# A change to a kernel

A Trainium2 kernel in raw Bass. Each change is traced through the code before it is run; then its result is given, and at the end why.

## The inputs

From the reference program:

~~~python
D_MODEL = 1024
BATCH = 1
SEQ = 512
DEPTH = 2
N_MEM = 256
HEAD_DIM = 64
MIX_WIDTH = 3 * D_MODEL // 4
MIX_HEADS = MIX_WIDTH // HEAD_DIM
MEM_HEADS = 4
MEM_WIDTH = MEM_HEADS * HEAD_DIM
NSA_KV_GROUPS = 4
NSA_GROUP_SIZE = MIX_HEADS // NSA_KV_GROUPS
KV_WIDTH = NSA_KV_GROUPS * HEAD_DIM
CMP_BLOCK = 32
CMP_STRIDE = 16
CMP_HIDDEN = 2 * HEAD_DIM
SEL_BLOCK = 64
SEL_TOPN = 16
WINDOW = 512
NSA_Q_BLOCK = 64
FORCE_SCORE = 1.0e4
NSA_IN = MIX_WIDTH + 6 * KV_WIDTH + 3 * MIX_HEADS + MEM_WIDTH
DECAY_LORA = 64
ICLR_LORA = 64
GATE_LORA = 160
RW_SHIFT = 3 * MIX_WIDTH + DECAY_LORA + ICLR_LORA + GATE_LORA
RW_IN = RW_SHIFT + MEM_WIDTH
GN_EPS = 64e-5
FFN_HIDDEN = -(-8 * D_MODEL // (3 * 256)) * 256
N_NSA = (DEPTH + 1) // 2
N_RWKV = DEPTH // 2
RMS_EPS = 1e-6
NEG_INF = -1e30
DEPTH_2 = 1
MEM_LEN = 256
D_MIX = D_MODEL
SSD_DIM = D_MIX // 2
SSD_HEAD_DIM = 64
SSD_HEADS = SSD_DIM // SSD_HEAD_DIM
SSD_GROUPS = 2
SSD_STATE = 64
CONV_K = 4
CHUNK = 128
SB_HEAD_DIM = 64
def setup_inputs(seed=0):
    out = dict(first_inputs(seed))
    for name, value in second_inputs(seed + 1).items():
        if name != "x":
            out[name + "_2"] = value
    return out
def setup_inputs(seed=0):
    import zlib
    import numpy as np
    out = dict(_drawn_inputs(seed))
    spreads = {}
    factors = {'norm_mem': 7.57,
     'rw_w2': 8.0,
     'rw_k_k': 2.924,
     'rw_lnx_b': 5.107,
     'norm_mix_g_2': 2.809,
     'conv_b_2': 4.397,
     'ssd_norm_g_2': 6.049,
     'sb_norm_g_2': 5.12,
     'norm_xa_g_2': 8.0,
     'norm_mem_g_2': 8.0,
     'norm_ff_g_2': 10.319,
     'final_g_2': 8.081}
    for name, (base, spread) in spreads.items():
        noise = np.random.default_rng([zlib.crc32(name.encode()), seed]).standard_normal(out[name].shape)
        drawn = base * np.exp(spread * noise) if base else spread * noise
        out[name] = __import__('jax').numpy.asarray(drawn.astype(out[name].dtype))
    for name, factor in factors.items():
        out[name] = (out[name] * factor).astype(out[name].dtype)
    return out
~~~

## The kernel

This version passes the check below. Parts that the changes do not touch are left out, as marked.

~~~python
import math
from contextlib import ExitStack
import numpy as np
import concourse.bass as bass
from concourse import mybir
F32 = mybir.dt.float32
F16 = mybir.dt.float16
BF16 = mybir.dt.bfloat16
ALU = mybir.AluOpType
ACT = mybir.ActivationFunctionType
AX = mybir.AxisListType
P = 128
D = 1024
KC = D // P
S = 512
TT = S // P
M = 256
HD = 64
# ... lines 19 to 21 left out
R1 = H1 // G1
MIX = H1 * HD
KV = G1 * HD
CB, CS = 32, 16
NCMP = (S - CB) // CS + 1
# ... lines 27 to 55 left out
NBANK = 4
# ... lines 57 to 67 left out
        self.sem, self.names = sem, names
# ... lines 69 to 72 left out
        self.n, self.bank, self.eng, self.order = n, n % NBANK, eng, order
        self.split = None
def block_stack(nc, a, out, upto=None):
    ctx = ExitStack()
    with ctx:
        def sb(name, shape, dt=F32):
            return ctx.enter_context(nc.sbuf_tensor(name, shape, dt))
        def sem(name):
            return ctx.enter_context(nc.semaphore(name))
# ... lines 82 to 84 left out
        hT = (h_hi, h_lo)
# ... lines 86 to 90 left out
        ident = sb("ident", [P, P])
# ... lines 92 to 111 left out
        rcol = sb("rcol", [P, 16])
# ... lines 113 to 120 left out
        gates = small[:, :, :].rearrange("p a b -> p (a b)")[:, 0:TT * 36].rearrange("p (t n) -> p t n", t=TT)
        banks = ctx.enter_context(nc.psum_tensor("banks", [P, 8, S], F32))
        bank = [banks[:, i, :] for i in range(8)]
        def blk(first, n=1, width=S):
            v = arena[:, first * S:first * S + n * width]
            return v.rearrange("p (n w) -> p n w", n=n)
        def parts(first, n, width=S):
            m = n * width // 2
            return tuple(arena[:, first * S + i * m:first * S + (i + 1) * m].bitcast(dt)
                         .rearrange("p (n w) -> p n w", n=n) for i, dt in enumerate((F16, BF16)))
# ... lines 131 to 133 left out
        acc_full = sem("acc_full")
        evac_v = sem("evac_v")
# ... lines 136 to 189 left out
        att_scores = sem("att_scores")
        att_max = sem("att_max")
        att_exp = sem("att_exp")
# ... lines 193 to 202 stand in the diff
        lora_in = sem("lora_in")
        rp_square = sem("rp_square")
        rp_sigma = sem("rp_sigma")
# ... lines 206 to 274 left out
        splits, units = [], []
# ... lines 276 to 296 left out
        def first():
# ... lines 298 to 366 left out
        POS = 256
# ... lines 368 to 375 left out
        def col(name, j, p0=0, p1=P):
# ... lines 377 to 384 left out
        x_tiles = [tile("va"[k % 2]) for k in range(KC // 2)]
        vec_tile = tile("v")
        x_tiles += [tile("va"[k % 2]) for k in range(KC // 2)]
# ... lines 388 to 390 left out
        def deferred(src, dst, gain, accs, n=S, k=KC, eps_col=0, rows=None, colr=None, gains=None):
# ... lines 392 to 409 left out
        def token_tile(w, c, width, h, tts, eng, k=KC):
            t = tile(eng)
            v = bank[t.bank][:, 0:len(tts) * width].rearrange("p (t w) -> p t w", t=len(tts))
            mm = [(v[:, i, :], [(h[b_][:, kk, tt * P:tt * P + P], w[a_][:, kk, c:c + width], w, kk) for kk in range(k)
                                for b_, a_ in ((0, "hi"), (0, "lo"), (1, "hi"))])
                  for i, tt in enumerate(tts)]
            until_tile(w, t)
            return t, mm, v
        hF = parts(36, KC)
        acc_a, acc_b = blk(52)[:, 0, :], blk(53)[:, 0, :]
        kmT = [blk(44 + 2 * l, 2, M) for l in range(2)]
# ... lines 421 to 427 stand in the diff
        nsa_jobs, cmp_jobs = [], []
        slopes = alibi_slopes(H1)
        pair = lambda h: (h // 6) * 3 + h % 3
        for gp in range(2):
            for r in range(3):
# ... lines 433 to 436 left out
                t, mm, v = feature_tile(w, 0, P, hT, "v")
# ... lines 438 to 449 left out
        mem_tiles = [tile("va"[k % 2]) for k in range(KC // 2)]
# ... lines 451 to 478 left out
        nsa_q, nsa_rest = nsa_jobs, []
        w = columns(wn, MIX + 6 * KV, 36)
        gate_job = token_tile(w, 0, 36, hT, range(TT), "v")
        for c0, dst in ((MIX + 2 * KV, ksT), (MIX + 4 * KV, kwT), (MIX + 6 * KV + 36, qmT)):
            w = columns(wn, c0, KV)
            for c in range(2):
                whole = dst is qmT
                t, mm, v = feature_tile(w, c * P, P, hT, "v")
                nsa_rest.append((t, mm, dst[:, c, :] if whole else [x[:, c, :] for x in dst], v, HD ** -0.5 if whole else 1.0))
# ... lines 488 to 495 stand in the diff
        kcb = blk(26)[:, 0, 0:2 * NCMP].rearrange("p (c n) -> p c n", c=2)
        kcb_parts = [blk(26)[:, 0, 64 + 32 * i:95 + 32 * i].bitcast(dt).rearrange("p (c n) -> p c n", c=2)
                     for i, dt in enumerate((F16, BF16))]
        vcb = blk(27)[0:NCMP, 0, 0:KV].rearrange("p (g d) -> p g d", g=G1)
        chid = blk(28)[:, 0, 0:248].rearrange("p (j n) -> p j n", j=2)
        ctmp = blk(28)[:, 0, 256:380]
        cmp_heads = [[6 * a_ + 3 * e + r for a_ in range(2) for r in range(3)] for e in range(2)]
        cmp_head = lambda x: cmp_heads[x // 6][x % 6]
        CU = blk(40, 3)[:, :, :].rearrange("p a w -> p (a w)")[:, 0:48 * NCMP].rearrange("p (x n) -> p x n", x=48)
        PTc = blk(28, 12)
# ... lines 506 to 512 stand in the diff
            k["s"] = [bank[2 * (n % 2) + w] for w in range(2)]
            k["P"] = [blk(pb[n % 4] + w)[:, 0, :] for w in range(2)]
            k["PT"] = [blk(ptb[n % 3] + w)[:, 0, :] for w in range(2)]
            k["st"] = stat[:, n % 3, :, :]
# ... lines 517 to 524 stand in the diff
        sides = [slice(0, HD), slice(HD, P)]
        for c in range(6):
            ob = bank[6 + c % 2]
            heads = [6 * (c // 3) + c % 3, 6 * (c // 3) + 3 + c % 3]
            for i in QORDER:
                for kind, (kT_, v_) in enumerate(((ksT, vs), (kwT, vw))):
                    N = (i + 1) * P
                    dd = dist[:, (TT - 1 - i) * P:S]
                    g0 = (1 + kind) * H1 + heads[0]
                    group((20, 22, 24, 6), (40, 42, 48), N=N, gates=[gates[:, i, g0 + 3 * w:g0 + 3 * w + 1] for w in range(2)],
                          first=([(ob[s_, :], vcb[:, h // R1, :], PTc[0:NCMP, h, :]) for h, s_ in zip(heads, sides)]
# ... lines 536 to 550 stand in the diff
                                 for hf in range(2)],
                          evac=(ob, 6 + c) if i == TT - 1 else None)
        mem_groups(0, qmT, (20, 22, 24, 6), (40, 42, 48), bank[6:8])
        att_stage["nsa"].append(len(groups))
        AHEAD_SCORES = 2
        def first_banks(name):
            for i in range(AHEAD_SCORES):
                groups[att_stage[name][0] + i]["s"] = [bank[4 + 2 * i + w] for w in range(2)]
        first_banks("nsa")
# ... lines 560 to 624 left out
        def out_pair(w_dram, pr):
            ts = [tile("v") for _ in range(2)]
            ps = [(summed_panel(min(4, FP - k0), out_rows(w_dram, pr, k0, min(4, FP - k0))), k0, min(4, FP - k0)) for k0 in range(0, FP, 4)]
            b_ = [6, 7, 4, 5] if pr % 2 else [(ts[0].n + i) % NBANK for i in range(4)]
# ... lines 629 to 738 left out
        mem2_tiles = [tile("va"[k % 2]) for k in range(KC // 2)]
# ... lines 740 to 751 left out
            t, mm, v = token_tile(w, 0, M, mn2, range(2), "va"[b % 2])
# ... lines 753 to 776 left out
        for c0, dst, sc in ((1288, q2, HD ** -0.5), (1800, k2, 1.0)):
# ... lines 778 to 781 left out
                gram_tiles = [tile("va"[i]) for i in range(2)]
# ... lines 783 to 790 left out
                t, mm, v = token_tile(w, 0, M, hT, range(2 * i, 2 * i + 2), "va"[i % 2])
# ... lines 792 to 824 left out
                t, mm, v = feature_tile(w, c * P, P, hF, "v")
                xq_jobs.append((t, mm, qx[:, 2 * b + c, :], v, P ** -0.5))
        att_stage["xa"] = [len(groups)]
# ... lines 828 to 834 stand in the diff
                      evac=(ob, h) if i2 == 1 else None)
        att_stage["xa"].append(len(groups))
        first_banks("xa")
        wxo_jobs = residual(a["w_xo_2"][0], hT, 4)
# ... lines 839 to 847 left out
        for pr in range(4):
# ... lines 849 to 852 left out
            b_ = [6, 7, 4, 5] if pr % 2 else [(ts[0].n + i) % NBANK for i in range(4)]
# ... lines 854 to 857 left out
        out_tiles = [(tile("va"[i // TT]), i % TT, i // TT) for i in range(2 * TT)]
# ... lines 859 to 937 left out
        def _(sp):
# ... lines 939 to 948 left out
            for tt in range(TT):
                read_out(sp, [t for t, tt_, _ in out_tiles if tt_ == tt])
                sp.dma_start(o[:, tt, :], out_sb[:, tt, :]).then_inc(out_sent, 16)
            sp.wait_ge(out_sent, 16 * TT)
        @block.gpsimd
        def _(pool):
# ... lines 955 to 990 left out
            for n, (t, _, dst, _, c) in enumerate(cmp_jobs):
                pool.wait_ge(evac_v, t.order + 1)
                p0 = POS + n // 2 * CS
# ... lines 994 to 1026 left out
                     pattern=[[P, TT], [-CS, NCMP]], channel_multiplier=1))
            fill(triu[:], 1.0, ([[1, P]], 0, -1, 0.0))
            link(ms(state[:], 0.0))
            pool.nop().then_inc(consts, 1)
            def attention(name):
# ... lines 1032 to 1037 stand in the diff
                        nc.gpsimd.tensor_scalar(p_, p_, g["st"][:, 3, 1:2], g["gates"][1], ALU.mult, ALU.mult).then_inc(att_weight_p, 1)
            attention("nsa")
            pool.wait_ge(att_max, 2 * att_stage["nsa"][1])
            link(ms(keep[:], 1.0))
            link(ms(keep[:, 0:S:CH], 0.0))
            link(nc.gpsimd.tensor_scalar(centre, eye2[:], -1.0 / HD, None, ALU.add))
            pool.nop().then_inc(consts, 1)
# ... lines 1045 to 1047 left out
            for c in range(NCH):
# ... lines 1049 to 1051 left out
                for l in range(6):
                    if l == NALT:
                        if c == 0:
                            for hf in range(2):
                                pool.wait_ge(att_hi, mem1[4 * hf + 3]["out0"] + 1)
                                nc.gpsimd.tensor_tensor(h_lo[:, 6 + hf, :], qm1[:, hf, :], h_hi[:, 6 + hf, :],
                                                        ALU.subtract).then_inc(att_out, 1)
# ... lines 1059 to 1136 left out
        def _(pe):
# ... lines 1138 to 1149 left out
            def products(t, sums, nm=None, between=None):
# ... lines 1151 to 1160 left out
                                pe.wait_ge(nm["sem"], nm["c"] + p[3] + 1)
                        last = mm(v, p[0], p[1], start=(i == 0), stop=(i == len(prods) - 1))
                last.then_inc(acc_full, 1)
            def turned(t, views):
# ... lines 1165 to 1167 left out
                last.then_inc(acc_full, 1)
# ... lines 1169 to 1185 left out
            def gemm_ahead(jobs, nm, ks=6, between=None):
                for cut in (slice(0, 3 * ks), slice(3 * ks, None)):
                    if cut.stop is None and between is not None:
                        row_sums(between)
                    for t, mm_, *_ in jobs:
# ... lines 1191 to 1196 left out
                                pe.wait_ge(nm["sem"], nm["c"] + p[3] + 1)
                            last = mm(v, p[0], p[1], start=p is prods[0], stop=p is prods[-1], skip_group_check=True)
                        if cut.stop is None:
                            last.then_inc(acc_full, 1)
# ... lines 1201 to 1213 left out
            def products_of(pr, l, before, root_of=None):
# ... lines 1215 to 1229 left out
                    for w, k0, kk in ps:
# ... lines 1231 to 1244 left out
                        if ends:
                            last.then_inc(pair_done if l == 2 else acc_full, 1)
                        product(w, w["summed"], 2, k0, kk, 2, x2, 1).then_inc(acc_full if ends and l < 2 else panel_read, 1)
                    for w, k0, kk in pr.get("rest", ()):
# ... lines 1249 to 1252 left out
                        for c, b in enumerate((x2, x3)):
# ... lines 1254 to 1257 left out
                            if ends:
                                last.then_inc(acc_full, 1)
# ... lines 1260 to 1276 left out
            def begun(job, name, np_, outs):
                t, sums_, _, v = job
                pe.wait_ge(att_exp, max(g["n"] for g in groups[0:att_stage[name][1]] if g["n"] % 2 == t.bank // 2) + 1)
# ... lines 1280 to 1284 left out
            def finished(job, np_):
# ... lines 1286 to 1288 left out
                    last = mm(v, p[0], p[1], start=False, stop=(i == len(rest) - 1), skip_group_check=True)
                last.then_inc(acc_full, 1)
            def attention(name, at=0, drain=[], busy={}):
# ... lines 1292 to 1312 stand in the diff
                    if g["first"] is not None:
                        for f_ in g["first"]:
                            mm(*f_, start=True, stop=False, **more)
                    nt = g["N"] // P
# ... lines 1317 to 1323 stand in the diff
                    last.then_inc(att_pv, 1)
# ... lines 1325 to 1331 stand in the diff
                        nc.tensor.transpose(bank[6][:, 0:P], ident[:], ident[:])
                    if i - TO_VALUES >= g0:
                        values(groups[i - TO_VALUES])
                    if g0 <= i - TO_TURN < g1:
                        turn(groups[i - TO_TURN])
# ... lines 1337 to 1358 left out
            for j in range(2):
# ... lines 1360 to 1366 left out
                last.then_inc(acc_full, 1)
            gemm(mem_jobs[0], mem_norm[0], mem_norm[0])
            gemm(mem_jobs[1], mem_norm[1])
            for j in range(2):
# ... lines 1371 to 1382 left out
                last.then_inc(acc_full, 1)
# ... lines 1384 to 1402 left out
            def first_scores():
                read_out(pe, jobs_of(nsa_jobs[0:-1]))
                pe.wait_ge(qk_lo, sum(isinstance(j[2], list) for j in nsa_jobs))
# ... lines 1406 to 1418 left out
            pe.wait_ge(att_out, groups[att_stage["nsa"][1] - 1]["out0"] + 1)
# ... lines 1420 to 1422 left out
            def block_products(st):
# ... lines 1424 to 1443 left out
                product(w["summed"], 1, t2, x1, 0, False).then_inc(acc_full, 1)
                product(w["summed"], 2, h2, x2, 1, False).then_inc(acc_full, 1)
# ... lines 1446 to 1472 left out
            def lora(j):
# ... lines 1474 to 1477 left out
                b_ = lambda n: bank[t[n].bank][:]
# ... lines 1479 to 1482 left out
            def mem_scores(g):
# ... lines 1484 to 1487 left out
                scored([(g["s"][w], u["q"], u["k"]) for w, u in enumerate(g["units"])]).then_inc(att_scores, 1)
            def mem_turn(g):
                n = g["n"]
                pe.wait_ge(att_weight, n + 1)
                pe.wait_ge(att_weight_p, n + 1)
                pe.wait_ge(att_copied, n)
                for w in range(2):
                    for t in range(2):
                        last = nc.tensor.transpose(bank[6][:, w * M + t * P:w * M + t * P + P], g["P"][w][:, t * P:t * P + P], ident[:])
                last.then_inc(att_turned, 1)
            def mem_values(g):
                n = g["n"]
                pe.wait_ge(att_copied, n + 1)
# ... lines 1501 to 1511 left out
            def rp_bonus(j):
                t = rp_tiles[j]["b"]
                if j == 4:
                    pe.wait_ge(att_copied, mem1[-1]["n"] + 1)
# ... lines 1516 to 1562 left out
            def tok(c, src, b_, turn=lambda hs: ident[hs, hs]):
                cs = slice(c * CH, c * CH + CH)
                small_mm(b_, lambda hs, j: src[hs, j, cs], lambda hs, j: turn(hs)).then_inc(rc_t, 1)
# ... lines 1566 to 1669 left out
            def ssd_tokens():
# ... lines 1671 to 1677 left out
                mm(bank[ac_tile.bank][:, 32:64], ones[:], small[:, 1, :], start=True, stop=True).then_inc(acc_full, 1)
                for g, t in enumerate(gram_tiles):
# ... lines 1680 to 1683 left out
                    last.then_inc(acc_full, 1)
# ... lines 1685 to 1725 left out
            def later(u):
                p, js = unit_pair(u)
                pe.wait_ge(sb_soft, u + 1)
                more = dict(start=False, stop=False, skip_group_check=True)
# ... lines 1730 to 1809 left out
            def turned_out(t, tt, kh):
# ... lines 1811 to 1813 left out
                last.then_inc(acc_full, 1)
# ... lines 1815 to 1823 left out
        def _(act):
# ... lines 1825 to 1827 left out
            def split_to(m):
                while at[0] <= m:
# ... lines 1830 to 1833 left out
                    else:
                        act.wait_ge(w_sum, w["nsum"] + (1 if w["sums"] == "first" else 3))
                    if w["opens"] and w["unit"]["n"] >= NSPLIT:
                        act.wait_ge(*units[w["unit"]["n"] - NSPLIT]["read"])
                    A(hi, raw, ACT.Copy).then_inc(split_hi, 1)
                    at[0] += 1
            def tile_in(t):
                if t.split is not None:
                    split_to(splits_until(t.split + AHEAD, t.split))
                act.wait_ge(acc_full, t.n + 1)
            def copy_out(t, dst, v, scale=1.0):
                tile_in(t)
                A(dst, v, ACT.Copy if isinstance(scale, float) else ACT.Identity, scale=scale).then_inc(evac_a, 1)
            nsquare = [0]
            def high(dn, k):
                if k == 0 and dn is n1a:
                    read_out(act, [vec_tile])
                A(dn["dst"][0][:, k, 0:dn["n"]], dn["src"][:, k, 0:dn["n"]], ACT.Identity, scale=dgain(dn, k)).then_inc(d_hi, 1)
# ... lines 1852 to 1862 left out
            def root(dn):
                act.wait_ge(d_part, dn["p"] + 1)
                n, nt, sc = dn["n"], dn["n"] // P, 1.0 / (dn["k"] * P)
# ... lines 1866 to 1898 left out
            def by_token(t, dst, v, tts, c0=0):
                tile_in(t)
                for i, tt in enumerate(tts):
                    last = A(dst[:, i, :], v[:, i, :], ACT.Identity, scale=rcol[:, c0 + tt:c0 + tt + 1])
                last.then_inc(evac_a, 1)
            def plain(jobs, then={}, n0=0):
# ... lines 1905 to 1911 stand in the diff
                    elif t.eng == "a":
                        by_token(t, dst, v, sc)
                    if i in then:
                        then[i]()
            def probs(g):
                n = g["n"]
                if n >= 4:
                    act.wait_ge(att_turned, n - 3)
                for w in range(2):
                    act.wait_ge(att_max, 2 * n + w + 1)
                    last = A(g["P"][w][:, 0:g["N"]], g["s"][w][:, 0:g["N"]], ACT.Exp, scale=-1.0,
                             bias=g["st"][:, 0, w:w + 1], accum_out=g["st"][:, 2, w:w + 1])
                last.then_inc(att_exp, 1)
            def attention(name, at=0):
# ... lines 1926 to 1935 stand in the diff
                    if g["evac"] is not None:
                        act.wait_ge(att_pv, g["n"] + 1)
                        A(h_hi[:, g["evac"][1], :], g["evac"][0][:], ACT.Copy).then_inc(att_hi, 1)
                for i in range(g0, g1 + TO_VALUES):
                    if g0 + at <= i < g1:
                        probs(groups[i])
                    if g0 <= i - TO_TURN < g1:
                        copy(groups[i - TO_TURN])
                    if i - TO_VALUES >= g0:
                        output(groups[i - TO_VALUES])
# ... lines 1946 to 1995 left out
            def gates_exp():
                act.wait_ge(gate_exp_in, 1)
                A(gates[:], gates[:], ACT.Exp, scale=-1.0).then_inc(gate_exp, 1)
# ... lines 1999 to 2001 left out
            def cmp_copies(xs):
                for x in xs[0::2]:
                    act.wait_ge(cmp_t, x + 1)
                    A(PTc[0:NCMP, cmp_head(x), :], bank[4 + x % 4][0:NCMP, :], ACT.Copy).then_inc(cmp_pt, 1)
            m = gate_job[0].split
# ... lines 2007 to 2013 stand in the diff
            def hidden(n):
                if n == 2:
                    act.wait_ge(q_lo, 3 * FP)
                act.wait_ge(hid_f32, n + 1)
                A(rest_in[0][n], up_b[n % 2], ACT.Copy).then_inc(hid_hi, 1)
            def pair_high(l, i):
                act.wait_ge(q_mix, l * FP + i + 1)
                A(pair_in[0][i], QB[i % 2][:, 0:NSET, :], ACT.Copy).then_inc(q_hi, 1)
            def swiglu_act(f, jw):
# ... lines 2023 to 2025 left out
                def term_f32(k):
# ... lines 2027 to 2029 left out
                    A(term_q[k % 2][:, 1:3, :], sets(xT[:, KP + k, :]), ACT.Identity, scale=dgain(nm, KP + k)).then_inc(term_in, 1)
                def term_high(k):
                    act.wait_ge(term_mix, KP * l + k + 1)
                    A(term[0][k], term_q[k % 2][:, 3:7, :], ACT.Copy).then_inc(term_hi, 1)
# ... lines 2034 to 2036 left out
                for g_, u_, e_, st, w in jobs:
                    t = g_[0]
                    split_to(split_ahead(w))
                    if st is not None:
                        act.wait_ge(first_done, st["first"])
                        if st["before"] is not None:
                            act.wait_ge(evac_v, st["before"]["ts"][1].order + 1)
                        A(term_t[:, 0:4:3, :], sets(bank[4]), ACT.Copy).then_inc(first_copied, 1)
# ... lines 2045 to 2072 left out
                for pr in pairs:
# ... lines 2074 to 2091 left out
                    act.wait_ge(first_done, pr["first"])
                    A(pair_t[:, 0:2, :], sets(bank[pr["banks"][0]][:]), ACT.Copy).then_inc(first_copied, 1)
# ... lines 2094 to 2137 left out
            def mem_copy(g):
                n = g["n"]
                act.wait_ge(att_turned, n + 1)
                if n - mem1[0]["n"] >= 2:
                    act.wait_ge(att_pv, n - 1)
                A(g["PTs"], bank[6], ACT.Copy).then_inc(att_copied, 1)
            def mem_probs(g):
                n = g["n"]
                if n - mem1[0]["n"] >= 3:
                    act.wait_ge(att_turned, n - 2)
# ... lines 2148 to 2192 left out
            for i, (t, _, dst, v, j, m) in enumerate(rw_jobs):
                if j is not None:
                    act.wait_ge(evac_v, t.order + 1)
                    A(dst, tzr[0:m, n % 2, :], ACT.Identity, scale=omu[0:m, j:j + 1]).then_inc(shifted, 1)
# ... lines 2197 to 2201 left out
            for c in range(2):
                A(h_hi[:, 6 + c, :], qm1[:, c, :], ACT.Copy).then_inc(att_hi, 1)
# ... lines 2204 to 2215 left out
            def gn_high(d):
                act.wait_ge(gn_out, d + 1)
                A(chunk(mix[0], d), chunk(rT, d), ACT.Copy).then_inc(mix_hi, 1)
            for c in range(NCH + 1):
# ... lines 2220 to 2222 left out
                if c:
                    act.wait_ge(rs_t, RS_T.at("u", c - 1))
                    A(Um, jn(bank[7][:, 0:384]), ACT.Copy).then_inc(rs_a, 1)
                if c == NCH:
                    break
                for nm_, dst, b_ in (("tokb", BT, 4), ("tokk", KT, 5), ("tokv", VT, 4)):
                    act.wait_ge(rc_t, RC_T.at(nm_, c))
                    A(dst[c % 2], jn(bank[b_][:, 0:384]), ACT.Copy).then_inc(rc_a, 1)
# ... lines 2231 to 2234 left out
                for l in range(1, 6):
                    for h in range(2):
                        act.wait_ge(rc_t, RC_T.at(f"y{l}{h}", c))
                        A(Ym[:, 3 * h:3 * h + 3, :], bank[h][:, 0:192].rearrange("p (j n) -> p j n", j=3),
                          ACT.Copy).then_inc(rc_a, 1)
# ... lines 2240 to 2244 left out
                    if j is not None:
                        act.wait_ge(gn_shift, j + 1)
                        A(gT[:, j, :], gT[:, j, :], ACT.Copy, scale=col("rw_lnx_w", j)).then_inc(gn_gain, 1)
# ... lines 2248 to 2262 left out
            A(rcol[:, 4:8], rcol[:, 4:8], ACT.Exp, scale=-0.5).then_inc(nf_root, 1)
# ... lines 2264 to 2269 left out
            for n, (t, _, dst, v, c) in enumerate(conv_jobs):
                split_to(splits_until(t.split + AHEAD, t.split))
                act.wait_ge(evac_v, t.order + 1)
                A(dst, tz2[:, n % 2, :], ACT.Identity, scale=col("conv_w_2", 18 + c), bias=col("conv_b_2", c)).then_inc(conv_a, 1)
# ... lines 2274 to 2323 left out
            for u in range(1, 4 * NP):
# ... lines 2325 to 2349 left out
                if u >= 14:
                    for k in range(2 * (u - 14), 2 * (u - 14) + 2):
                        act.wait_ge(ssd_scaled, k + 1)
                        A(h_hi[:, k, :], zT[:, k, :], ACT.Identity, scale=col("ssd_norm_g_2", k)).then_inc(ssd_cast, 1)
# ... lines 2354 to 2389 left out
            for pr in ff_pairs:
                for i in range(5):
# ... lines 2392 to 2394 left out
                    if i == 2:
                        if pr["n"]:
                            act.wait_ge(evac_v, ff_pairs[pr["n"] - 1]["ts"][1].order + 1)
                        act.wait_ge(first_done, pr["first"])
                        A(last_t[:, 0:2, :], sets(bank[pr["banks"][0]][:]), ACT.Copy).then_inc(first_copied, 1)
# ... lines 2400 to 2402 left out
            for t, tt, kh in out_tiles:
                if t.eng == "a":
                    tile_in(t)
                    A(out_sb[:, tt, kh * 512:kh * 512 + 512], bank[t.bank][:], ACT.Identity,
                      scale=rcol[:, tt:tt + 1]).then_inc(evac_a, 1)
        @block.vector
        def _(dve):
# ... lines 2410 to 2412 left out
            def split_to(m):
                while at[0] <= m:
# ... lines 2415 to 2426 left out
                    V.tensor_tensor(lo_, raw, hi, ALU.subtract).then_inc(split_lo, 1)
                    at[0] += 1
            def tile_in(t):
                if t.split is not None:
                    split_to(splits_until(t.split + AHEAD, t.split))
                dve.wait_ge(acc_full, t.n + 1)
# ... lines 2433 to 2438 left out
            def low(dn, k):
                n = dn["n"]
                dve.wait_ge(d_hi, dn["c"] + k + 1)
                V.scalar_tensor_tensor(dn["dst"][1][:, k, 0:n], dn["src"][:, k, 0:n], dgain(dn, k), dn["dst"][0][:, k, 0:n],
                                       ALU.mult, ALU.subtract).then_inc(d_lo, 1)
            def by_token(t, dst, v, tts, c0=0):
                tile_in(t)
# ... lines 2446 to 2451 stand in the diff
                    split_to(splits_until(t.split + AHEAD, t.split))
                    if isinstance(dst, list):
                        n = n0 if back is None else back[0] + 1
# ... lines 2455 to 2457 left out
                        V.scalar_tensor_tensor(tzs[:, n % 2, :], v, 1.0 / HS, rows, ALU.mult, ALU.mult).then_inc(evac_v, 1)
                        if back is not None:
                            qk_rest(*back)
# ... lines 2461 to 2467 stand in the diff
                    if back is not None and not isinstance(dst, list):
                        qk_rest(*back)
                        back = None
# ... lines 2471 to 2474 left out
            def qk_rest(n, dst, sc):
                dve.wait_ge(qk_hi, n + 1)
                V.scalar_tensor_tensor(dst[1], tzs[:, n % 2, :], sc, dst[0], ALU.mult, ALU.subtract).then_inc(qk_lo, 1)
# ... lines 2478 to 2496 left out
            def hidden(n):
                dve.wait_ge(hid_hi, n + 1)
                V.tensor_tensor(rest_in[1][n], up_b[n % 2], rest_in[0][n], ALU.subtract).then_inc(hid_lo, 1)
            def shape(g):
                n = g["n"]
                N = g["N"]
                dve.wait_ge(att_scores, n + 1)
                for w, u in enumerate(g["units"]):
                    V.tensor_tensor_reduce(g["s"][w][:, 0:N], g["s"][w][:, 0:N], u["D"], -u["slope"], 3.0e38,
                                           ALU.add, ALU.min, g["st"][:, 0, w:w + 1]).then_inc(att_max, 1)
            def attention(name, at=0):
                g0, g1 = att_stage[name]
                def weigh(g):
                    st = g["st"]
                    dve.wait_ge(att_exp, g["n"] + 1)
                    if g["n"] >= 3:
                        dve.wait_ge(att_weight_p, g["n"] - 2)
                    V.reciprocal(st[:, 3, :], st[:, 2, :]).then_inc(att_share, 1)
                    dve.wait_ge(att_share, g["n"] + 1)
# ... lines 2516 to 2529 stand in the diff
                        b_, c = g["evac"]
                        V.tensor_tensor(h_lo[:, c, :], b_[:], h_hi[:, c, :], ALU.subtract).then_inc(att_out, 1)
                for i in range(g0, g1 + TO_VALUES):
                    if g0 + at <= i < g1:
                        shape(groups[i])
                    if g0 <= i - 1 < g1:
                        weigh(groups[i - 1])
                    if g0 <= i - TO_TURN < g1:
                        copy(groups[i - TO_TURN])
# ... lines 2539 to 2610 left out
            V.tensor_tensor(kcb_parts[1], kcb[:], kcb_parts[0], ALU.subtract).then_inc(kcb_split, 1)
# ... lines 2612 to 2614 left out
            def gates_in():
                t, _, v = gate_job
                tile_in(t)
                V.tensor_tensor(gates[:], v, rcol[:, 0:TT].unsqueeze(2).broadcast_to([P, TT, 36]), ALU.mult).then_inc(evac_v, 1)
                dve.wait_ge(evac_v, t.order + 1)
                V.tensor_tensor(gates[:], gates[:], bcast[:, 0:36].unsqueeze(1).broadcast_to([P, TT, 36]), ALU.add).then_inc(gate_exp_in, 1)
# ... lines 2621 to 2649 left out
            def cmp_copies(xs):
                for x in xs[1::2]:
                    dve.wait_ge(cmp_t, x + 1)
                    V.tensor_copy(PTc[0:NCMP, cmp_head(x), :], bank[4 + x % 4][0:NCMP, :]).then_inc(cmp_ptv, 1)
# ... lines 2654 to 2661 left out
            def pair_mixed(l, i):
                b11, b21, b22, t1, t3, t2, t4, b12 = (QB[i % 2][:, j, :] for j in range(8))
                dve.wait_ge(q_prod, l * FT + 2 * i + 2)
                V.tensor_tensor(QB[i % 2][:, 3:5, :], QB[i % 2][:, 0:4:2, :], QB[i % 2][:, 7:8, :].broadcast_to([P, 2, M]),
                                ALU.subtract).then_inc(pair_sum, 1)
                dve.wait_ge(pair_sum, 2 * (l * FP + i) + 1)
                V.scalar_tensor_tensor(t2, b22, -1.0, t1, ALU.mult, ALU.subtract).then_inc(pair_sum, 1)
# ... lines 2669 to 2671 left out
                else:
                    V.scalar_tensor_tensor(t4, t2, -1.0, b21, ALU.mult, ALU.subtract).then_inc(q_mix, 1)
            def term_mixed(l, k):
# ... lines 2675 to 2678 left out
                V.scalar_tensor_tensor(q[:, 6, :], q[:, 5, :], -1.0, q[:, 1, :], ALU.mult, ALU.subtract).then_inc(term_mix, 1)
            def term_low(l, k):
                dve.wait_ge(term_hi, KP * l + k + 1)
                V.tensor_tensor(term[1][k], term_q[k % 2][:, 3:7, :], term[0][k], ALU.subtract).then_inc(term_lo, 1)
            def block_gate(st, gate):
                x1, x2, x3 = (sets(bank[b]) for b in (5, 6, 7))
                p1, t_, y_, p5 = (term_t[:, j, :] for j in range(4))
                dve.wait_ge(first_copied, st["first"])
                dve.wait_ge(acc_full, st["ts"][0].n + 1)
# ... lines 2688 to 2691 left out
                dve.wait_ge(acc_full, st["ts"][1].n + 1)
# ... lines 2693 to 2695 left out
            def pair_low(l, i):
                dve.wait_ge(q_hi, l * FP + i + 1)
                V.tensor_tensor(pair_in[1][i], QB[i % 2][:, 0:NSET, :], pair_in[0][i], ALU.subtract).then_inc(q_lo, 1)
            def pair_added(l, pr):
# ... lines 2700 to 2702 left out
                dve.wait_ge(first_copied, pr["first"])
                dve.wait_ge(acc_full, ts[0].n + 1)
# ... lines 2705 to 2708 left out
                dve.wait_ge(acc_full, ts[1].n + 1)
                V.tensor_tensor(c21, x3[:, 0, :], u3, ALU.add)
                link(V.tensor_tensor(pair_t[:, 0:4:2, :], x2, pair_t[:, 0:4:2, :], ALU.add))
                for x_, c_, sc in ((sets(xT[:, k, :]), pair_t[:, 0:4:2, :], 1.0 / PROD_SCALE),
                                   (sets(xT[:, k + 1, :]), pair_t[:, 5:7, :], -1.0 / PROD_SCALE)):
                    V.scalar_tensor_tensor(x_, c_, sc, x_, ALU.mult, ALU.add).then_inc(evac_v, 1)
            def swiglu_dve(f):
                nm, jobs, pairs, l, then = f
                for g_, u_, e_, st, w in jobs:
                    i, hf = divmod(e_, 2)
                    split_to(split_ahead(w))
                    dve.wait_ge(acc_full, g_[0].n + 1)
# ... lines 2721 to 2733 left out
                    else:
                        dve.wait_ge(acc_full, u_[0].n + 1)
# ... lines 2736 to 2806 left out
                V.tensor_scalar(g["P"][0], g["P"][0], st[:, 3, 0:1], None, ALU.mult).then_inc(att_weight, 1)
# ... lines 2808 to 2930 left out
            for c in range(NCH + 1):
# ... lines 2932 to 2962 left out
                for l in range(1, 6):
                    for f_, w_ in (("a", 0), ("b", 1)):
                        for h in range(2):
# ... lines 2966 to 2969 left out
                            t_, b_ = T2[:, h, w_, :], bank[2 + 2 * w_ + h][:, 0:192]
# ... lines 2971 to 3250 left out
~~~

## The check

Each version is built for the chip and then run in the instruction-level simulator with its race detector on. The run must end, and the outputs must be finite and agree with the reference within bounds. A version can fail by a data race, a semaphore race, a deadlock, NaN or inf, wrong values, a read of memory that it has not written, or a refusal by the build. The simulator fills memory that was never written with NaN and refuses most reads of bytes that still belong to an earlier tile. The race detector takes semaphore waits and drains, with what follows from them, as order. Queue order serves between TensorE's matmuls and transposes, except in the row-tile case below; on another engine it does not order a compute instruction's write after an earlier compute instruction's read, whatever the distance. It also counts as data races, when nothing orders them, two engines on one PSUM bank and 32-partition quadrant, reads included; two matmuls from different row tiles of one tiling mode into one bank and quadrant; and two Pool instructions in which different Q7 cores both read or both write the same 16 partitions, the cores being counted from each operand's start partition. A wait on an engine's compute instruction covers its earlier compute instructions. Most reads of SBUF or PSUM bytes last written under another tensor's name are refused, padding included.

## Change 1, to the kernel above

~~~diff
--- before.py
+++ after.py
@@ -193,10 +193,13 @@
         att_weight = sem("att_weight")
         att_share = sem("att_share")
         att_weight_p = sem("att_weight_p")
-        att_copied_v = sem("att_copied_v")
         att_turned = sem("att_turned")
         att_copied = sem("att_copied")
         att_pv = sem("att_pv")
+        att_turned_0 = sem("att_turned_0")
+        att_high_0 = sem("att_high_0")
+        att_low = sem("att_low")
+        value_hi = sem("value_hi")
         att_out = sem("att_out")
         shifted = sem("shifted")
         lora_mid = sem("lora_mid")
@@ -421,7 +424,7 @@
         vm = [blk(45 + 2 * l, 2, M) for l in range(2)]
         qT = parts(0, 6)
         ksT, kwT, qmT = parts(10, 2), parts(12, 2), blk(14, 2)
-        vs, vw = blk(16, 4, KV), blk(18, 4, KV)
+        vs, vw = parts(16, 4, KV), parts(18, 4, KV)
         tzs = blk(8, 2)
         n1a = deferred(xT, hT, ("norm1", 0), [acc_a], rows=rsb[:, :], colr=rcol[:, 0:TT])
         wn = a["nsa_w_in"][0]
@@ -488,8 +491,8 @@
         for c0, v_ in ((MIX + 3 * KV, vs), (MIX + 5 * KV, vw)):
             w = columns(wn, c0, KV)
             for i in range(2):
-                t, mm, v = token_tile(w, 0, KV, hT, range(2 * i, 2 * i + 2), "va"[i % 2])
-                nsa_rest.append((t, mm, v_[:, 2 * i:2 * i + 2, :], v, range(2 * i, 2 * i + 2)))
+                t, mm, v = token_tile(w, 0, KV, hT, range(2 * i, 2 * i + 2), "v")
+                nsa_rest.append((t, mm, tuple(x[:, 2 * i:2 * i + 2, :] for x in v_), v, range(2 * i, 2 * i + 2)))
         nsa_jobs = nsa_q + nsa_rest
         cmp_bank = lambda i, e: bank[4 + 2 * e + i // 2][:, i % 2 * 6 * NCMP:i % 2 * 6 * NCMP + 6 * NCMP]
         cmp_turns = [range(0, 4), range(4, 8), range(8, H1)]
@@ -506,7 +509,7 @@
         groups = []
         att_stage = {}
         nout = [0]
-        ncopy_v = [0]
+        ngated = [0]
         def group(pb, ptb, **k):
             n = len(groups)
             k["n"] = n
@@ -517,8 +520,9 @@
             k["out0"] = nout[0]
             if k.get("evac") is not None:
                 nout[0] += 1
-            ncopy_v[0] += k["copy_v"]
-            k["copies_v"] = ncopy_v[0]
+            ngated[0] += k["gated"]
+            k["gated_n"] = ngated[0]
+            k["PT2"] = [[blk(ptb[n % 3] + w)[:, 0, h * M:h * M + M].bitcast(dt) for w in range(2)] for h, dt in enumerate((F16, BF16))]
             groups.append(k)
         zeros = sb("zeros", [P, M])
         att_stage["nsa"] = [0]
@@ -536,15 +540,15 @@
                                  if i == QORDER[0] and kind == 0 else None),
                           units=[dict(q=[x[s_, c, i * P:i * P + P] for x in qT], k=[x[s_, c // 3, 0:N] for x in kT_], D=dd,
                                       o=ob[s_, i * P:i * P + P], start=False, slope=slopes[h],
-                                      v=[v_[:, t, h // R1 * HD:h // R1 * HD + HD] for t in range(i + 1)])
+                                      v=[[x[:, t, h // R1 * HD:h // R1 * HD + HD] for t in range(i + 1)] for x in v_])
                                  for h, s_ in zip(heads, sides)],
                           evac=(ob, c) if (i == QORDER[-1] and kind == 1) else None, ob=(i == QORDER[0] and kind == 0),
-                          copy_v=(kind == 1))
+                          gated=True)
         def mem_groups(l, qm, pb, ptb, out_banks):
             for c in range(2):
                 ob = out_banks[c]
                 for i in range(TT):
-                    group(pb, ptb, N=M, gates=None, first=None, ob=(i == 0), copy_v=False,
+                    group(pb, ptb, N=M, gates=None, first=None, ob=(i == 0), gated=False,
                           units=[dict(slope=1.0, q=qm[hf * HD:hf * HD + HD, c, i * P:i * P + P], k=kmT[l][hf * HD:hf * HD + HD, c, :],
                                       D=zeros[:, :], o=ob[hf * HD:hf * HD + HD, i * P:i * P + P], start=True,
                                       v=[vm[l][:, t, (2 * c + hf) * HD:(2 * c + hf + 1) * HD] for t in range(2)])
@@ -828,7 +832,7 @@
         for h in range(XH):
             ob = bank[6 + h % 2]
             for i2 in range(2):
-                group((8, 10, 12, 20), (14, 16, 18), N=M, gates=None, first=None, ob=(i2 == 0), copy_v=False,
+                group((8, 10, 12, 20), (14, 16, 18), N=M, gates=None, first=None, ob=(i2 == 0), gated=False,
                       units=[dict(slope=1.0, q=qx[:, h, i * P:i * P + P], k=kxT[:, h, :], D=zeros[:, :], o=ob[:, i * P:i * P + P],
                                   start=True, v=[vx[:, t, h * P:h * P + P] for t in range(2)])
                              for i in (2 * i2, 2 * i2 + 1)],
@@ -1032,6 +1036,9 @@
                 for g in groups[att_stage[name][0]:att_stage[name][1]]:
                     p_ = g["P"][1][:, 0:g["N"]]
                     pool.wait_ge(att_share, g["n"] + 1)
+                    if g["gates"] is not None:
+                        p0 = g["P"][0][:, 0:g["N"]]
+                        nc.gpsimd.tensor_scalar(p0, p0, g["st"][:, 3, 0:1], g["gates"][0], ALU.mult, ALU.mult).then_inc(att_weight, 1)
                     if g["gates"] is None:
                         nc.gpsimd.tensor_scalar(p_, p_, g["st"][:, 3, 1:2], None, ALU.mult).then_inc(att_weight_p, 1)
                     else:
@@ -1292,21 +1299,22 @@
                 g0, g1 = att_stage[name]
                 def turn(g):
                     n = g["n"]
-                    pe.wait_ge(att_weight, n + 1)
-                    pe.wait_ge(att_weight_p, n + 1)
-                    if n:
-                        pe.wait_ge(att_copied, n)
-                        if groups[n - 1]["copy_v"]:
-                            pe.wait_ge(att_copied_v, groups[n - 1]["copies_v"])
                     for w in range(2):
+                        pe.wait_ge((att_weight, att_weight_p)[w], n + 1)
+                        if n and groups[n - 1]["gated"]:
+                            pe.wait_ge(att_low, 2 * groups[n - 1]["gated_n"] - 1 + w)
+                        elif n:
+                            pe.wait_ge(att_copied, n)
                         for t in range(g["N"] // P):
                             last = nc.tensor.transpose(bank[4 + w][:, t * P:t * P + P], g["P"][w][:, t * P:t * P + P], ident[:])
+                        if w == 0 and g["gated"]:
+                            last.then_inc(att_turned_0, 1)
                     last.then_inc(att_turned, 1)
                 def values(g):
                     n = g["n"]
                     pe.wait_ge(att_copied, n + 1)
-                    if g["copy_v"]:
-                        pe.wait_ge(att_copied_v, g["copies_v"])
+                    if g["gated"]:
+                        pe.wait_ge(att_low, 2 * g["gated_n"])
                     if g["ob"] and g["out0"] >= 2:
                         pe.wait_ge(att_out, g["out0"] - 1)
                     more = dict(skip_group_check=True)
@@ -1317,7 +1325,12 @@
                     turns = [(w, t) for w in range(2) for t in range(nt)]
                     if g["units"][0]["o"].shape[0] == HD:
                         turns.sort(key=lambda wt: wt[1])
-                    for w, t in turns:
+                    for t in range(nt) if g["gated"] else ():
+                        for a_, b_ in ((0, 0), (0, 1), (1, 0)):
+                            for w, u in enumerate(g["units"]):
+                                last = mm(u["o"], u["v"][a_][t], g["PT2"][b_][w][:, t * P:t * P + P], start=False,
+                                          stop=(t == nt - 1 and a_ == 1), **more)
+                    for w, t in () if g["gated"] else turns:
                         u = g["units"][w]
                         last = mm(u["o"], u["v"][t], g["PT"][w][:, t * P:t * P + P], start=(u["start"] and t == 0),
                                   stop=(t == nt - 1), **more)
@@ -1325,7 +1338,7 @@
                 for i in range(g0, g1 + TO_VALUES):
                     before, behind = busy.get(i - g0, (0, 0))
                     for n in range(before):
-                        nc.tensor.transpose(bank[6][:, 0:P], ident[:], ident[:])
+                        nc.tensor.transpose(bank[2 if i == g0 + 2 else 6][:, 0:P], ident[:], ident[:])
                     if g0 + at <= i < g1:
                         scores(groups[i])
                     for n in range(behind):
@@ -1905,7 +1918,12 @@
                 nlist = n0
                 for i, (t, _, dst, v, sc) in enumerate(jobs):
                     split_to(splits_until(t.split + AHEAD, t.split))
-                    if isinstance(dst, list):
+                    if isinstance(dst, tuple):
+                        act.wait_ge(acc_full, t.n + 1)
+                        for n, tt in enumerate(sc):
+                            last = A(dst[0][:, n, :], v[:, n, :], ACT.Identity, scale=rcol[:, tt:tt + 1])
+                        last.then_inc(value_hi, 1)
+                    elif isinstance(dst, list):
                         act.wait_ge(evac_v, t.order + 1)
                         A(dst[0], tzs[:, nlist % 2, :], ACT.Copy if isinstance(sc, float) else ACT.Identity, scale=sc).then_inc(qk_hi, 1)
                         nlist += 1
@@ -1926,10 +1944,16 @@
                 g0, g1 = att_stage[name]
                 def copy(g):
                     n = g["n"]
-                    act.wait_ge(att_turned, n + 1)
                     if n >= 3:
                         act.wait_ge(att_pv, n - 2)
-                    for w in range(1 if g["copy_v"] else 2):
+                    if g["gated"]:
+                        act.wait_ge(att_turned_0, g["gated_n"])
+                        A(g["PT2"][0][0][:, 0:g["N"]], bank[4][:, 0:g["N"]], ACT.Copy).then_inc(att_high_0, 1)
+                        act.wait_ge(att_turned, n + 1)
+                        A(g["PT2"][0][1][:, 0:g["N"]], bank[5][:, 0:g["N"]], ACT.Copy).then_inc(att_copied, 1)
+                        return
+                    act.wait_ge(att_turned, n + 1)
+                    for w in range(2):
                         last = A(g["PT"][w][:, 0:g["N"]], bank[4 + w][:, 0:g["N"]], ACT.Copy)
                     last.then_inc(att_copied, 1)
                 def output(g):
@@ -2007,7 +2031,8 @@
             split_to(splits_until(m + AHEAD, m))
             plain(nsa_rest, {0: gates_exp, 3: cmp_exp,
                              6: lambda: cmp_copies(cmp_turns[0]), 7: lambda: cmp_copies(cmp_turns[1]),
-                             8: lambda: (cmp_copies(cmp_turns[2]), [probs(g) for g in groups[0:AHEAD_SCORES]])}, len(nsa_q))
+                             8: lambda: cmp_copies(cmp_turns[2]),
+                             9: lambda: [probs(g) for g in groups[0:AHEAD_SCORES]]}, len(nsa_q))
             if upto == "nsa":
                 return
             attention("nsa", AHEAD_SCORES)
@@ -2446,6 +2471,7 @@
                 for i, tt in enumerate(tts):
                     last = V.tensor_scalar(dst[:, i, :], v[:, i, :], rcol[:, c0 + tt:c0 + tt + 1], None, ALU.mult)
                 last.then_inc(evac_v, 1)
+            nvalue = [0]
             def plain(jobs, rows=rsb[:, :], c0=0, then={}, n0=0):
                 back = None
                 for i, (t, _, dst, v, sc) in enumerate(jobs):
@@ -2461,7 +2487,14 @@
                         back = (n, dst, sc)
                     elif t.eng == "v":
                         tile_in(t)
-                        if isinstance(sc, range):
+                        if isinstance(dst, tuple):
+                            dve.wait_ge(value_hi, nvalue[0] + 1)
+                            nvalue[0] += 1
+                            for n, tt in enumerate(sc):
+                                last = V.scalar_tensor_tensor(dst[1][:, n, :], v[:, n, :], rcol[:, tt:tt + 1], dst[0][:, n, :],
+                                                              ALU.mult, ALU.subtract)
+                            last.then_inc(evac_v, 1)
+                        elif isinstance(sc, range):
                             by_token(t, dst, v, sc, c0)
                         else:
                             V.scalar_tensor_tensor(dst, v, (sc or 1.0) / HS, rows, ALU.mult, ALU.mult).then_inc(evac_v, 1)
@@ -2516,14 +2549,14 @@
                     p_ = g["P"][0][:, 0:g["N"]]
                     if g["gates"] is None:
                         V.tensor_scalar(p_, p_, st[:, 3, 0:1], None, ALU.mult).then_inc(att_weight, 1)
-                    else:
-                        V.tensor_scalar(p_, p_, st[:, 3, 0:1], g["gates"][0], ALU.mult, ALU.mult).then_inc(att_weight, 1)
                 def copy(g):
-                    if g["copy_v"]:
-                        dve.wait_ge(att_turned, g["n"] + 1)
+                    if g["gated"]:
                         if g["n"] >= 3:
                             dve.wait_ge(att_pv, g["n"] - 2)
-                        V.tensor_copy(g["PT"][1][:, 0:g["N"]], bank[5][:, 0:g["N"]]).then_inc(att_copied_v, 1)
+                        for w in range(2):
+                            dve.wait_ge(*((att_high_0, g["gated_n"]), (att_copied, g["n"] + 1))[w])
+                            V.tensor_tensor(g["PT2"][1][w][:, 0:g["N"]], bank[4 + w][:, 0:g["N"]], g["PT2"][0][w][:, 0:g["N"]],
+                                            ALU.subtract).then_inc(att_low, 1)
                 def output(g):
                     if g["evac"] is not None:
                         dve.wait_ge(att_hi, g["out0"] + 1)
~~~

### Trace

1. The hunks in order.
- Semaphores: `att_copied_v` goes; `att_turned_0`, `att_high_0`, `att_low` and `value_hi` come.
- `vs`, `vw` become `parts(16, 4, KV)` and `parts(18, 4, KV)`, F16/BF16 pairs.
- The four value tiles all become "v" tiles with tuple destinations.
- `ncopy_v` becomes `ngated`. `group` gains `PT2`, two 16-bit halves inside each PT block.
- The nsa units' `v` is a list of two lists; `gated=True` for the nsa pairs, False for mem and xa.
- Pool weighs `P[0]` of gated groups and increments `att_weight`.
- PE `turn` waits per side; `values` makes three products per t when gated.
- The dummy transposes go to bank 2 at `i == g0 + 2`.
- ACT `plain` gains the tuple branch; ACT `copy` writes `PT2[0]`; `probs` of groups 0 and 1 move to index 9.
- DVE `plain` gains the low half; `weigh` drops the gated multiply; `copy` subtracts into `PT2[1]`.

2. Space and shape of the values. `parts(16, 4, KV)` gives m = 4*256/2 = 512 float columns, so high is block 16 and low is block 17. Block 18 does the same with 19. This is the old footprint. `PT2[h]` takes floats h*256 to h*256+255 of one block, which is 512 16-bit elements, and the largest N is 512. Each block stays inside itself.

3. Are the value products legal? The operands are F16 with F16, F16 with BF16, and BF16 with F16. `token_tile` in the same kernel already multiplies `h[b_]` by `w[a_]` over the same kind of pair. K = 128, the output is 64 partitions by 128 columns. The matmuls have start=False, following the `first` matmuls with start=True over all 512 columns. The terms are hi·hi, hi·lo and lo·hi, so only lo·lo is dropped.

4. The value evacuation. ACT waits `acc_full`, writes `dst[0]`, increments `value_hi`. DVE does `tile_in(t)`, then `dve.wait_ge(value_hi, nvalue[0] + 1)` for 1, 2, 3, 4. ACT issues its four in the same order. Both engines read one bank, but DVE starts after ACT has completed. `evac_v` then implies both reads are done, so PE may reuse the bank after `read_out`.

5. Can this evacuation deadlock? The value jobs are indices 6 to 9 of `nsa_rest`. DVE job 7 waits for ACT job 7, which follows `cmp_copies(cmp_turns[0])`. That waits on `cmp_t` from PE. The interleaving on PE is left out. `probs` moved after index 9, so job 9's `value_hi` no longer stands behind `att_max`, which DVE produces. No cycle shows in the printed lines.

6. Bank 4 and 5 through a gated group. For n = 0: PE side 0 goes to bank 4 and raises `att_turned_0` to 1. ACT waits 1, copies, `att_high_0` = 1. DVE waits 1, subtracts, `att_low` = 1. PE side 1 goes to bank 5, `att_turned` = 1, ACT `att_copied` = 1, DVE then `att_low` = 2. At turn(1), side 0 waits `2 * 1 - 1 + 0` = 1 and side 1 waits 2. Each wait covers both readers of its bank. Middle group 24 (gated_n 25): turn(25) waits 49 and 50. Group 48 is ungated after gated 47 (gated_n 48) and waits 95 and 96. Group 49 takes the `elif`, `att_copied` 49. All the counts agree.

7. The PT ring. Slots go by n % 3. ACT and DVE both wait `att_pv` n-2 before writing, so group n-3 has been multiplied. `values` waits `att_copied` n+1 and `att_low` 2*gated_n, so all four pieces are in place.

8. Early reads of bank 4: group 0's scores sit in banks 4 and 5. `att_weight` now comes from Pool after `att_share`, which follows `att_exp`, raised after both exponentials. Side 0 of turn(0) is therefore after the last read of its scores.

9. The statistics ring, n % 3. DVE waits `att_weight_p` n-2 before the reciprocal. Pool issues the `P[0]` multiply before the `P[1]` one whose increment is waited, and a wait on an engine's compute instruction covers its earlier compute instructions. The new Pool read is covered.

10. Who raises `att_weight`? The diff leaves two producers. Pool does `nc.gpsimd.tensor_scalar(p0, ...).then_inc(att_weight, 1)` for gated groups. DVE does `V.tensor_scalar(p_, ...).then_inc(att_weight, 1)` for groups with `gates is None`. The nsa stage has 6*4*2 = 48 gated groups, 0 to 47, then 8 memory groups, 48 to 55. Can DVE's increment for 48 land before Pool's for 47?
 DVE weigh(48) waits `att_exp` 49, then `att_weight_p` 46, then its own `att_share` 49. Pool's increment for 47 waits only `att_share` 48 and then takes its own time. `att_weight_p` 46 covers Pool groups 0 to 45. `att_exp` 49 needs probs(48), which needs `att_turned` 45, groups 0 to 44. None of these names Pool's work on 47.

11. Does DVE's queue close it through `copy`? At i = 49 DVE does shape(49), weigh(48), copy(49 - TO_TURN). Before it, at i = 48, came copy(48 - TO_TURN). `TO_TURN` is defined in lines left out. If it were 1, copy(47) would wait `att_copied` 48, hence Pool's 47, and the increments would be ordered. If it is 2 or more, copy(46) or earlier is the latest, and that covers Pool only to 46. The separate literal `groups[i - 1]` for weigh beside `i - TO_TURN`, the P ring of four and the `att_turned` n-3 wait fit a distance of 2 rather than 1.

12. The consequence at distance 2. turn(47) does `pe.wait_ge(att_weight, 48)`. Pool's 47 increments for groups 0 to 46 plus DVE's for 48 make 48. The wait may pass while Pool is still multiplying `P[0]` of group 47. Side 0 no longer waits on `att_weight_p`, so the transpose of `P[0]` could also read half-weighted data. In the old code DVE alone raised `att_weight`.
 `att_out` is also raised by Pool and DVE, but Pool first waits `att_hi` there; no such wait links the two producers here.

13. Dummy transposes into bank 2. At `g0 + 2` scores(2) use banks 0 and 1. Bank 2 was a tile bank, and `first_scores` reads out `nsa_jobs[0:-1]` only. Whether the last tile lies in bank 2, and whether `busy` holds index 2, is in lines left out. This stays an open, lesser doubt.

14. Weighing. Evacuation, ring and bank waits hold by count. The riskiest place is `att_weight`, raised by Pool up to group 47 and by DVE from 48 with no order between them unless `TO_TURN` is 1. The forecast is a semaphore race at the wait of turn(47), where different increments can meet the value 48. It ranks before the data race on `P[0]` that follows from it, and before the bank 2 doubt.

Verdict before the run: it fails with a semaphore race (chance of passing: 24 in 100).

### Result

The version failed with a semaphore race.

~~~text
SemaphoreRace: DVE (I-21257) increments semaphore 163:att_weight from 48 to 49 and is not ordered after PE (I-4327)'s wait for it >= 47, which can be met by Pool (I-1048) (incremented it to 47) and also by this update: on hardware the wait may pass after either.
~~~

## Trying a fix

Steps 10 to 12 found this: `att_weight` 48 to 49 is DVE's increment for group 48, the wait for 47 is PE's in `turn(46)`, and Pool's increment to 47 is group 46's. DVE must follow Pool through group 47; a wait in `weigh` orders it.

~~~diff
--- before.py
+++ after.py
@@ -2549,4 +2549,5 @@
                     p_ = g["P"][0][:, 0:g["N"]]
                     if g["gates"] is None:
+                        dve.wait_ge(att_weight, g["n"])
                         V.tensor_scalar(p_, p_, st[:, 3, 0:1], None, ALU.mult).then_inc(att_weight, 1)
                 def copy(g):
~~~

For group 48 DVE waits for 48, exactly Pool's increments for groups 0 to 47, so its own comes after every increment that PE's waits up to 48 counted. Pool's group 47 needs only `att_share` 48, which DVE raised in `weigh(47)`, so no cycle appears. Later groups wait on counts that DVE has already issued. The risk is a count in the left-out memory stage before "xa", or a later fault hidden so far; both seem small. Chance of passing: 87 in 100.

The patched version passed the check.

The pass confirms that a wait in `weigh` closes the race within the check; the patched version was not run on a chip. It cures the fault: DVE cannot raise `att_weight` for group 48 until Pool has raised it for all gated groups. In exchange, DVE's queue stands before the multiply of group 48 until Pool has finished its last gated `P[0]` multiply. From group 49 on the wait asks for DVE's own earlier increments as well. The change's split of the work stays whole.

## Why change 1 failed

The deciding rule is this: for a wait for at least a count, another increment is safe when it is ordered after the wait, or after the increments that the wait counted. DVE's increment for group 48 is ordered neither after the wait of `turn(46)` nor after Pool's increment for group 46. Before change 1 DVE alone raised `att_weight` in this stage. A chip could be harmed too: the Trainium skill's architecture page says that engines run in parallel and meet only through semaphores, so side 0 could transpose a `P[0]` not yet weighed.

The trace in hindsight. The forecast was right, by the true cause. Step 10 decided it: two producers of `att_weight`, with `att_weight_p` 46 covering only Pool groups 0 to 45.

Step 11 is false in "fit a distance of 2 rather than 1". At distance 2, copy(46) would precede weigh(48) and wait `att_high_0` 47, which lies behind the wait of `turn(46)`; the report needs at least 3. That step guessed at a left-out constant.

Steps 12 and 14 place the race at the wait of `turn(47)`; the reported one is `turn(46)`, one group earlier. The text before the patch credits steps 10 to 12 with the wait of `turn(46)`, but they name only that of `turn(47)`. The later wait is open too, since DVE's increment is ordered neither after it nor after Pool's for group 47.

The patched version keeps the bank 2 transposes and the evacuation order, so the check finds no fault in what steps 5 and 13 left open. The `P[0]` race of step 12 is closed with the semaphore race, because Pool's increment for group 47 must now be among those that meet the wait of `turn(47)`.

To carry over. When part of one engine's work moves to another under a per-item condition, list every increment of its semaphore across the switch. Check that the first increment of the engine that takes over at the switch, here DVE at group 48, is ordered after the waits meant for the other engine's last ones, or after the increments that those waits count.
